# A change to a kernel

A Trainium2 kernel in Tile. Each change is traced through the code before it is run; then its result is given, and at the end why.

## The inputs

From the reference program:

~~~python
D_MODEL = 2048
BATCH = 1
SEQ = 512
DEPTH = 1
DEC_BATCH = 8
DEC_SEQ = 16
PAST_LEN = 512
CHUNK = 64
QBLOCK = 128
HEAD_DIM = 128
SB_HEADS = 6
BAND_HEADS = 6
MEM_HEADS = 4
SB_WIDTH = SB_HEADS * HEAD_DIM
BAND_WIDTH = BAND_HEADS * HEAD_DIM
MEM_WIDTH = MEM_HEADS * HEAD_DIM
N_MEM = 256
BAND_LEFT_CHUNKS = 8
BAND_ROWS = BAND_LEFT_CHUNKS * CHUNK
MAX_REL = 256
IN_WIDTH = 4 * SB_WIDTH + 4 * BAND_WIDTH + 2 * MEM_WIDTH + 3 * D_MODEL
RMS_EPS = 1e-6
NEG_INF = -1e30
kernel_name = "sandwich_gated_stickbreak_chunkband_stream_step"
_drawn_inputs = setup_inputs
def setup_inputs(seed: int = 0) -> dict:
    key = jax.random.key(seed)
    ks = jax.random.split(key, 24)
    nrm = lambda k, shape, scale: jax.random.normal(k, shape, jnp.float32) * scale
    band_rows = min(BAND_ROWS, PAST_LEN)
    return {
        'x_prompt': nrm(ks[0], (BATCH, SEQ, D_MODEL), 1.0),
        'x_sample': nrm(ks[1], (DEC_BATCH, DEC_SEQ, D_MODEL), 1.0),
        'cache_sb_k': nrm(ks[2], (DEPTH, DEC_BATCH, PAST_LEN, SB_HEADS, HEAD_DIM), 1.0),
        'cache_sb_v': nrm(ks[3], (DEPTH, DEC_BATCH, PAST_LEN, SB_HEADS, HEAD_DIM), 1.0),
        'cache_band_k': nrm(ks[4], (DEPTH, DEC_BATCH, band_rows, BAND_HEADS, HEAD_DIM), 1.0),
        'cache_band_v': nrm(ks[5], (DEPTH, DEC_BATCH, band_rows, BAND_HEADS, HEAD_DIM), 1.0),
        'cache_mem_k': nrm(ks[6], (DEPTH, DEC_BATCH, N_MEM, MEM_HEADS, HEAD_DIM), 1.0),
        'cache_mem_v': nrm(ks[7], (DEPTH, DEC_BATCH, N_MEM, MEM_HEADS, HEAD_DIM), 1.0),
        'mem_prompt': nrm(ks[8], (BATCH, N_MEM, D_MODEL), 1.0),
        'g_pre': 1.0 + nrm(ks[9], (DEPTH, D_MODEL), 0.02),
        'w_in': nrm(ks[10], (DEPTH, D_MODEL, IN_WIDTH), D_MODEL ** -0.5),
        'rel_bias': nrm(ks[11], (DEPTH, BAND_HEADS, 2 * MAX_REL + 1), 0.1),
        'g_mem': 1.0 + nrm(ks[12], (DEPTH, D_MODEL), 0.02),
        'w_mem_kv': nrm(ks[13], (DEPTH, D_MODEL, 2 * MEM_WIDTH), D_MODEL ** -0.5),
        'w_up_sb': nrm(ks[14], (DEPTH, SB_WIDTH, D_MODEL), SB_WIDTH ** -0.5),
        'w_up_band': nrm(ks[15], (DEPTH, BAND_WIDTH, D_MODEL), BAND_WIDTH ** -0.5),
        'w_up_mem': nrm(ks[16], (DEPTH, MEM_WIDTH, D_MODEL), MEM_WIDTH ** -0.5),
        'w_out': nrm(ks[17], (DEPTH, D_MODEL, D_MODEL), D_MODEL ** -0.5),
        'g_post': 1.0 + nrm(ks[18], (DEPTH, D_MODEL), 0.02),
    }
def setup_inputs(seed=0):
    import zlib
    import numpy as np
    out = dict(_drawn_inputs(seed))
    spreads = {}
    factors = {'rel_bias': 4.855, 'g_mem': 2.902, 'g_post': 4.021}
    for name, (base, spread) in spreads.items():
        noise = np.random.default_rng([zlib.crc32(name.encode()), seed]).standard_normal(out[name].shape)
        drawn = base * np.exp(spread * noise) if base else spread * noise
        out[name] = __import__('jax').numpy.asarray(drawn.astype(out[name].dtype))
    for name, factor in factors.items():
        out[name] = (out[name] * factor).astype(out[name].dtype)
    return out
~~~

## The kernel

This version passes the check below. Parts that the changes do not touch are left out, as marked.

~~~python
from contextlib import ExitStack
import concourse.bass as bass
import concourse.tile as tile
from concourse import mybir
from concourse.masks import make_identity
from concourse._compat import with_exitstack
F32 = mybir.dt.float32
F32R = mybir.dt.float32r
AF = mybir.ActivationFunctionType
ALU = mybir.AluOpType
AX = mybir.AxisListType
PSUM = bass.MemoryType.PSUM
DRAM = bass.MemoryType.DRAM
P = 128
D = 2048
KB = D // P
KH = KB // 2
TP = 512
NB = 8
TS = 16
NT = TP + NB * TS
HF = NT // 2
PAST = 512
NMEM = 256
REL = 256
EXT = 656
EPS = 1e-6
NEG = -1e30
SCALE = 128.0 ** -0.5
B = dict(wr=3, wh=4, wl=4, kc=2, kt=4, vc=8, b=2, e=2, raw=1, q=1, k=1, v=1, wt=1)
LATE = 4
FIRST = 4
C_SB, C_BD, C_MM, C_GATE = 0, 3072, 6144, 7168
# ... lines 34 to 41 left out
):
    nc = tc.nc
    PE, ACT, DVE, POOL, SP = nc.tensor, nc.scalar, nc.vector, nc.gpsimd, nc.sync
    KQ = SP
# ... lines 46 to 48 left out
    pw = ctx.enter_context(tc.tile_pool(name="pw", bufs=2))
    const = ctx.enter_context(tc.tile_pool(name="const", bufs=1))
    xs = ExitStack()
    xpool = xs.enter_context(tc.tile_pool(name="xpool", bufs=1, side="right"))
    dpool = ctx.enter_context(tc.tile_pool(name="dpool", bufs=1, space=DRAM))
    ident = const.tile([P, P], F32, name="ident")
    make_identity(nc, ident)
    msb = const.tile([P, P], F32, name="msb")
    nsb = const.tile([P, P], F32, name="nsb")
    xq = [[None, None], [None, None]]
    for i, j in ((0, 0), (1, 0), (0, 1), (1, 1)):
        xq[i][j] = tuple(xpool.tile([P, KH, HF], F32R, name=f"x{n}{i}{j}") for n in "hl")
    rext_d = dpool.tile([6, EXT], F32, name="rext_d")
    kv_d = dpool.tile([NMEM, 1024], F32, name="kv_d")
    osg_d = [dpool.tile([P, NT], F32, name=f"osg_d{i}") for i in range(16)]
    b12_d = dpool.tile([P, KH, HF], F32, name="b12_d")
    raw_d = [[dpool.tile([P, NT], F32, name=f"raw_d{n}_{h}") for h in range(6)] for n in range(4)]
    sig_d = [dpool.tile([P, NT], F32, name=f"sig_d{i}") for i in range(3 * KB)]
    def rows_of(prompt, sample, t):
        return prompt[t * P:(t + 1) * P] if t < 4 else sample
    def by_stream(ap):
        return ap.rearrange("p (a j i) -> p j a i", a=2, i=TS)
    def by_group(ap):
        return ap.rearrange("p (j a i) -> p j a i", a=2, i=TS)
    def split(hi, lo, src):
        ACT.copy(hi, src)
        DVE.tensor_tensor(lo, src, hi.bitcast(F32), op=ALU.subtract)
    class Slab:
        def __init__(self, tiles, step):
            self.tiles, self.step = tiles, step
        def __getitem__(self, at):
            return self.tiles[at[1] // self.step][:, at[1] % self.step]
    def parts_of(srcs, pool=None, bufs=None):
        hs, ls = [], []
        for src in srcs:
            shape = list(src.shape)
            wh = (pool or pw).tile(shape, F32R, tag="wh", name="wh", bufs=bufs or B["wh"])
            wl = (pool or pw).tile(shape, F32R, tag="wl", name="wl", bufs=bufs or B["wl"])
            split(wh, wl, src)
            hs.append(wh)
            ls.append(wl)
        step = srcs[0].shape[1]
        return Slab(hs, step), Slab(ls, step)
    def load_w(src, shape, pool=None, bufs=None):
        raw = pw.tile(shape, F32, tag="wr", name="wr", bufs=B["wr"])
        SP.dma_start(raw, src)
        step = 512 // shape[2]
        return parts_of([raw[:, k:min(k + step, shape[1])] for k in range(0, shape[1], step)], pool, bufs)
    def rms_scale(ss, pool, tag):
        t = pool.tile([P, 4], F32, tag=tag, name=tag)
        v, s, r, q = (t[:, i:i + 1] for i in range(4))
        DVE.tensor_scalar(v, ss, 1.0 / D, EPS, op0=ALU.mult, op1=ALU.add)
        ACT.activation(s, v, AF.Sqrt)
        DVE.reciprocal(r, s)
        DVE.tensor_tensor(q, r, r, op=ALU.mult)
        DVE.tensor_tensor(q, q, v, op=ALU.mult)
        DVE.tensor_scalar(q, q, -0.5, 1.5, op0=ALU.mult, op1=ALU.add)
        DVE.tensor_tensor(r, r, q, op=ALU.mult)
        return r
    def last_on(engine):
        return next(i for i in reversed(nc.cur_bb.bb.instructions) if i.engine == engine.engine)
    last_mm, back = None, False
    psx = ExitStack()
    ps_acc = psx.enter_context(tc.tile_pool(name="ps_acc", bufs=2, space=PSUM))
    ps_a = psx.enter_context(tc.tile_pool(name="ps_a", bufs=4, space=PSUM))
    def bank(name, own=False):
        return ps_a.tile([P, 512], F32, tag="ps" if own else "pa", name=name, bufs=1 if own else 3)
    def mm3(out, ah, al, bh, bl, start, stop):
        PE.matmul(out, ah, bh, start=start, stop=False)
        PE.matmul(out, ah, bl, start=False, stop=False)
        PE.matmul(out, al, bh, start=False, stop=stop)
    def proj(w, col, kn, src, acc, half=8, back=False):
        starts = range(0, kn, half)
        for i0, k0 in enumerate(reversed(starts) if back else starts):
            n = min(half, kn - k0)
            wh, wl = load_w(w[k0 * P:(k0 + n) * P, col:col + P].rearrange("(k p) c -> p k c", p=P), [P, n, P])
            for k in range(n):
                bh, bl = src(k0 + k)
                first, last = i0 == 0 and k == 0, i0 == len(starts) - 1 and k == n - 1
                for a, b, f, l in ((wh, bh, True, False), (wh, bl, False, False), (wl, bh, False, True)):
                    for s in range(2):
                        PE.matmul(acc[:, s, :HF], a[:, k], b[s],
                                  start=first and f, stop=last and l)
    def x_proj(col, acc):
        nonlocal last_mm, back
        with tc.issue_after(last_mm or last_on(PE)):
            proj(w_in, col, KB, x_src, acc, back=back)
        last_mm, back = last_on(PE), False
    def x_src(k):
        h, l = ([xq[k // KH][j][n][:, k % KH] for j in range(2)] for n in range(2))
        return h, l
    def new_acc():
        return ps_acc.tile([P, 2, 512], F32, tag="acc", name="acc")
    def halves(t):
        return t.rearrange("p (s n) -> p s n", s=2)
    with ExitStack() as m0:
        pm = m0.enter_context(tc.tile_pool(name="pm", bufs=1))
        rb = pm.tile([6, 2 * REL + 1], F32, name="rb")
        rext = pm.tile([6, EXT], F32, name="rext")
        def sumsq(xr):
            junk = pm.tile([P, D], F32, tag="junk", name="junk")
            ss = pm.tile([P, 1], F32, tag="ss", name="ss", bufs=2)
            ACT.activation(junk, xr, AF.Square, accum_out=ss)
            return ss
        def raw_rows():
            return pm.tile([P, D], F32, tag="xr", name="xr", bufs=4)
        gm = pm.tile([KB, P], F32, name="gm")
        SP.dma_start(gm, g_mem.rearrange("l (k p) -> (l k) p", p=P))
        grow = pm.tile([1, D], F32, name="grow")
        SP.dma_start(grow, g_pre[0:1, :])
        ones = pm.tile([1, P], F32, name="ones")
        POOL.memset(ones, 1.0)
        mem = [raw_rows() for _ in range(2)]
        def load_mem(q):
            for t in range(2):
                SP.dma_start(mem[t][:, q * 512:(q + 1) * 512], mem_prompt[0, t * P:(t + 1) * P, q * 512:(q + 1) * 512])
# ... lines 165 to 167 left out
        gT = pm.tile([P, KB], F32, name="gT")
        DVE.tensor_copy(gT, tp[:, :KB])
        mh = pm.tile([P, KB, NMEM], F32R, name="mh")
        ml = pm.tile([P, KB, NMEM], F32R, name="ml")
        def mem_blocks(k0):
            tp = bank("tp", k0 % 8 == 6).rearrange("p (k n) -> p k n", k=2)
            for kk in range(2):
                k = k0 + kk
                for t in range(2):
                    PE.transpose(tp[:, kk, t * P:(t + 1) * P], mem[t][:, k * P:(k + 1) * P], ident)
                g = gT[:, k:k + 1]
                ACT.activation(mh[:, k], tp[:, kk], AF.Copy, scale=g)
                DVE.scalar_tensor_tensor(ml[:, k], tp[:, kk], g, mh[:, k].bitcast(F32),
                                         op0=ALU.mult, op1=ALU.subtract)
        mtmp = pm.tile([P, P], F32, name="mtmp")
        POOL.memset(mtmp, 1.0)
        POOL.affine_select(mtmp, mtmp, pattern=[[-TS, NB], [-1, TS]], compare_op=ALU.is_gt,
                           fill=0.0, base=0, channel_multiplier=1)
        POOL.affine_select(mtmp, mtmp, pattern=[[TS, NB], [0, TS]], compare_op=ALU.is_ge,
                           fill=0.0, base=TS - 1, channel_multiplier=-1)
# ... lines 188 to 190 left out
        gbx = pm.tile([P, D], F32, name="gbx")
        mr = []
        def mem_rms():
            for t in range(2):
                mr.append(rms_scale(sumsq(mem[t]), pm, f"rsm{t}"))
        xrs = []
        def load_x(t):
            xrs.append(raw_rows())
            SP.dma_start(xrs[t], rows_of(x_p, x_s, t))
# ... lines 200 to 214 left out
        def load_bias():
            SP.dma_start(rb, rel_bias[0])
            DVE.tensor_copy(rext[:, 0:384], rb[:, 129:513])
            DVE.tensor_copy(rext[:, 384:EXT], rb[:, 512:513].to_broadcast([6, EXT - 384]))
            POOL.dma_start(rext_d, rext)
        extra = {}
        def spread_g():
            for n in range(4):
                t = bank("gb", n == 3)
                PE.matmul(t, ones, grow[:, n * 512:(n + 1) * 512], start=True, stop=True)
                ACT.copy(gbx[:, n * 512:(n + 1) * 512], t)
        for at, f in (*((0, lambda q=q: load_mem(q)) for q in range(1, 4)), (2, spread_g),
                      *((at, lambda t=t: load_x(t)) for t, at in enumerate((4, 5, 7, 8, 9))), (6, mem_rms),
                      *((at, lambda t=t: norm_x(t)) for t, at in enumerate((5, 6, 8, 9, 10))), (15, load_bias)):
            extra.setdefault(at, []).append(f)
        for cb in range(2):
            acc = new_acc()
# ... lines 232 to 243 left out
            kv = pm.tile([P, 2, 512], F32, tag="kv", name="kv")
# ... lines 245 to 248 left out
    stg = ctx.enter_context(tc.tile_pool(name="stg", bufs=3))
    def zero_padded(nkb):
        qm = pa.tile([P, 4, 64], F32, name=f"qm{nkb}")
        wTm = pa.tile([P, nkb, 4, 64], F32, name="wTm")
        for t in (qm, wTm):
            POOL.memset(t, 0.0)
        return qm, wTm
    def masked(t, lead):
        ap = t[:, 0, 0, 0:TS] if lead else t[:, 0, 0:TS]
        part = list(ap.ap[0])
        n = (lead or 1) * 4
        return bass.AP(tensor=ap.tensor, offset=ap.offset, ap=[part, [64, n], [48, 2], [1, TS]])
    def ext_ap(h, off, dims):
        t = rext_d[h:h + 1, off:off + 1]
        return bass.AP(tensor=t.tensor, offset=t.offset, ap=dims)
    def ins_of(x):
        return x.ins if hasattr(x, "ins") else x
    def interleave(*gens):
        gens = list(gens)
        while gens:
            for g in list(gens):
                try:
                    next(g)
                except StopIteration:
                    gens.remove(g)
    def loaded(n, h):
        t = pa.tile([P, NT], F32, tag=f"l{n}", name=f"l{n}")
        SP.dma_start(t, raw_d[n][h])
        return t
    def transposed(col, n, raw):
        if raw is not None:
            return loaded(n, raw)
        acc = new_acc()
        x_proj(col, acc)
        t = pa.tile([P, NT], F32, tag=f"l{n}", name=f"l{n}")
        ACT.copy(halves(t), acc[:, :, :HF])
        return t
    def head_q(col, need_new=True, raw=None):
        t = transposed(col, 0, raw)
        qs = t[:, TP:]
        qh = pa.tile([P, TP], F32R, tag="qh", name="qh", bufs=B["q"])
        ql = pa.tile([P, TP], F32R, tag="ql", name="ql", bufs=B["q"])
        split(qh, ql, t[:, :TP])
        qr = None
        if need_new:
            qr = pa.tile([P, P], F32, tag="qr", name="qr")
            ACT.copy(by_group(qr), by_stream(qs))
        DVE.tensor_copy(masked(qm, 0), by_stream(qs))
        return qh, ql, qr
    def natural_new(src, outs, name):
        new = pa.tile([P, P], F32, tag=name, name=name)
        t1 = bank("t1")
        PE.transpose(t1[:, :P], src[:, TP:], ident)
        ACT.copy(new, t1[:, :P])
        POOL.dma_start(outs, new)
        return new
    def head_k(col, outp, outs, raw):
        kr = transposed(col, 1, raw)
        kh = pa.tile([P, TP], F32R, tag="kh", name="kh", bufs=B["k"])
        kl = pa.tile([P, TP], F32R, tag="kl", name="kl", bufs=B["k"])
        split(kh, kl, kr[:, :TP])
        nat = pa.tile([P, TP], F32, tag="nat", name="natk")
        DVE.transpose(nat, kr[:, :TP])
        for a in range(4):
            KQ.dma_start(outp[:, 32 * a:32 * a + 32].rearrange("(c i) j -> i c j", i=32),
                         nat[32 * a:32 * a + 32].rearrange("p (c j) -> p c j", j=32))
        natural_new(kr, outs, "kn")
        kn = pa.tile([P, P], F32, tag="knT", name="knT")
        ACT.copy(kn, kr[:, TP:])
        return kn, kh, kl
    def head_v(col, outp, outs, raw):
        vt = transposed(col, 2, raw)
        nat = pa.tile([P, 4, P], F32, tag="nat", name="nat")
        t0 = bank("t0")
        for t in range(4):
            PE.transpose(t0[:, t * P:(t + 1) * P], vt[:, t * P:(t + 1) * P], ident)
        DVE.tensor_copy(nat, t0.rearrange("p (t n) -> p t n", t=4))
        POOL.dma_start(outp.rearrange("(t p) e -> p t e", p=P), nat)
        vn = natural_new(vt, outs, "vn")
        vh = pa.tile([P, 4, P], F32R, tag="vh", name="vh", bufs=B["v"])
        vl = pa.tile([P, 4, P], F32R, tag="vl", name="vl", bufs=B["v"])
        split(vh, vl, nat)
        return vn, vh, vl
    def head_g(col, raw=None):
        sg = stg.tile([P, NT], F32, tag="sig", name="sg")
        if raw is not None:
            SP.dma_start(sg, raw_d[3][raw])
            return sg
        acc = new_acc()
        x_proj(col, acc)
        ACT.activation(halves(sg), acc[:, :, :HF], AF.Sigmoid)
        DVE.tensor_tensor(halves(sg), acc[:, :, :HF], halves(sg), op=ALU.mult)
        return sg
    def w_tiles():
        return (pa.tile([P, 1024], F32R, tag="wth", name="wth", bufs=B["wt"]), pa.tile([P, 1024], F32R, tag="wtl", name="wtl", bufs=B["wt"]))
    def causal_prompt(q, k, v, sg, kind, strip):
        qh, ql, kh, kl, vh, vl = *q, *k, *v
        for pair in (1, 0):
            nkb = 2 * pair + 2
            wth, wtl = (t.rearrange("p (k n) -> p k n", n=256) for t in w_tiles())
            POOL.memset(wth[:, nkb - 1, 0:P].bitcast(F32), 0.0)
            POOL.memset(wtl[:, nkb - 1, 0:P].bitcast(F32), 0.0)
            for ql_ in (1, 0):
                qb = 2 * pair + ql_
                nk = (qb + 1) * P
                n = max(256, nk)
                c = slice(qb * P, (qb + 1) * P)
                s = bank("s")
                mm3(s[:, :n], qh[:, c], ql[:, c], kh[:, :n], kl[:, :n], True, True)
                b = pa.tile([P, NT], F32, tag="b", name="b", bufs=B["b"])
                if kind == "sb":
                    e = pa.tile([P, NT], F32, tag="e", name="e", bufs=B["e"])
                    ACT.activation(b[:, :nk], s[:, :nk], AF.Sigmoid, scale=SCALE)
                    ACT.activation(e[:, :nk], s[:, :nk], AF.Sigmoid, scale=-SCALE)
                    for t, f in ((b, 0.0), (e, 1.0)):
                        POOL.affine_select(t[:, nk - P:nk], t[:, nk - P:nk], pattern=[[-1, P]],
                                           compare_op=ALU.is_gt, fill=f, base=0, channel_multiplier=1)
                    stick(b, e, nk)
                else:
                    DVE.scalar_tensor_tensor(b[:, :nk], s[:, :nk], SCALE, strip[:, 0:nk][:, ::-1],
                                             op0=ALU.mult, op1=ALU.add)
                    softmax(b[:, :nk], b[:, :nk])
                yield
                tp = bank("tp")
                for kb in range(qb + 1):
                    PE.transpose(tp[:, kb * P:(kb + 1) * P], b[:, kb * P:(kb + 1) * P], ident)
                cc = slice(ql_ * P, (ql_ + 1) * P)
                split(wth[:, :qb + 1, cc], wtl[:, :qb + 1, cc], tp[:, :nk].rearrange("p (k n) -> p k n", n=P))
                yield
            o = bank("o")
            for kb in range(nkb):
                mm3(o[:, :256], vh[:, kb], vl[:, kb], wth[:, kb], wtl[:, kb], kb == 0, kb == nkb - 1)
            c = slice(pair * 256, pair * 256 + 256)
            DVE.tensor_tensor(sg[:, c], o[:, :256], sg[:, c], op=ALU.mult)
            yield
    def stick(b, e, n):
        DVE.tensor_tensor_scan(e[:, 0:n][:, ::-1], e[:, 0:n][:, ::-1], e[:, 0:n][:, ::-1], 1.0,
                               op0=ALU.mult, op1=ALU.bypass)
        DVE.tensor_tensor(b[:, 0:n - 1], b[:, 0:n - 1], e[:, 1:n], op=ALU.mult)
    def softmax(p, s, scale=1.0):
        t = pa.tile([P, 3], F32, tag="sm", name="sm", bufs=4)
        DVE.tensor_reduce(t[:, 0:1], s, op=ALU.max, axis=AX.X, negate=True)
        if scale != 1.0:
            DVE.tensor_scalar(t[:, 0:1], t[:, 0:1], scale, None, op0=ALU.mult)
        ACT.activation(p, s, AF.Exp, bias=t[:, 0:1], scale=scale, accum_out=t[:, 1:2])
        DVE.reciprocal(t[:, 2:3], t[:, 1:2])
        DVE.tensor_scalar(p, p, t[:, 2:3], None, op0=ALU.mult)
    def mem_prompt_att(q, k, v, sg):
        qh, ql, kh, kl, vh, vl = *q, *k, *v
        wth, wtl = (t.rearrange("p (k n) -> p k n", n=512) for t in w_tiles())
        for qb in range(4):
            c = slice(qb * P, (qb + 1) * P)
            s = bank("s")
            mm3(s[:, :NMEM], qh[:, c], ql[:, c], kh, kl, True, True)
            b = pa.tile([P, NT], F32, tag="b", name="b", bufs=B["b"])[:, :NMEM]
            softmax(b, s[:, :NMEM], SCALE)
            yield
            tp = bank("tp")
            for kb in range(2):
                PE.transpose(tp[:, kb * P:(kb + 1) * P], b[:, kb * P:(kb + 1) * P], ident)
            split(wth[:, :, c], wtl[:, :, c], tp[:, :NMEM].rearrange("p (k n) -> p k n", n=P))
            yield
        o = bank("o")
        for kb in range(2):
            mm3(o, vh[:, kb], vl[:, kb], wth[:, kb], wtl[:, kb], kb == 0, kb == 1)
        DVE.tensor_tensor(sg[:, :TP], o, sg[:, :TP], op=ALU.mult)
    def sample_att(ck, cv, qr, kr, vn, sg, kind, strips):
        nkb = ck.shape[1] // P
        nc_ = nkb * P
        new = kind != "mm"
        vcs = {}
        def load_v(b):
            t = pa.tile([P, 4, P], F32, tag="vc", name="vc", bufs=B["vc"])[:, :nkb]
            SP.dma_start(t, cv[b].rearrange("(k p) e -> p k e", p=P))
            return t
        def load_k(b):
            t = pa.tile([P, 32, 32], F32, tag="kc", name="kc", bufs=B["kc"])[:, :2 * nc_ // 32]
            for a in range(4):
                SP.dma_start(t[32 * a:32 * a + 32],
                             ck[b:b + 2, :, 32 * a:32 * a + 32].rearrange("b (c j) i -> j (b c) i", j=32))
            return t.rearrange("p c i -> p (c i)")
        s = bank("s", True)
        for par in range(2):
            kts = []
            for j in range(0, 4, 2):
                kc = load_k(4 * par + j)
                for h in range(2):
                    kt = pa.tile([P, TP], F32, tag="kt", name="kt", bufs=B["kt"])[:, :nc_]
                    DVE.transpose(kt, kc[:, h * nc_:(h + 1) * nc_])
                    kts.append(kt)
                    yield
            def score(j):
                return PE.matmul(s[32 * j:32 * j + 32, :nc_], qm[:, j, par * 32:par * 32 + 32], kts[j],
                                 start=par == 0, stop=par == 1, tile_position=(0, 32 * j))
            with tc.issue_after(ins_of(score(3))):
                for j in range(3):
                    score(j)
            yield
        at = "b" if kind == "sb" else "e"
        b = pa.tile([P, NT], F32, tag=at, name=at, bufs=B[at])[:, :NT if new else nc_]
        if new:
            s2 = bank("s2")
            PE.matmul(s2[:, :P], qr, kr, start=True, stop=True)
        if kind == "sb":
            e = pa.tile([P, NT], F32, tag="e", name="e", bufs=B["e"])
            for src, c in ((s, slice(0, TP)), (s2[:, :P], slice(TP, NT))):
                ACT.activation(b[:, c], src, AF.Sigmoid, scale=SCALE)
                ACT.activation(e[:, c], src, AF.Sigmoid, scale=-SCALE)
            POOL.tensor_tensor(b[:, TP:], b[:, TP:], msb, op=ALU.mult)
            DVE.tensor_tensor(e[:, TP:], e[:, TP:], nsb, op=ALU.max)
            stick(b, e, NT)
        elif kind == "bd":
            for src, c, st in ((s, slice(0, TP), strips[0]), (s2[:, :P], slice(TP, NT), strips[1])):
                DVE.scalar_tensor_tensor(b[:, c], src, SCALE, st[:, ::-1], op0=ALU.mult, op1=ALU.add)
            softmax(b, b)
        else:
            softmax(b[:, :nc_], s[:, :nc_], SCALE)
        yield
        for b_ in range(NB):
            vcs[b_] = load_v(b_)
        tp = bank("tp")
        for kb in range(nkb):
            PE.transpose(tp[:, kb * P:(kb + 1) * P], b[:, kb * P:(kb + 1) * P], ident)
        ACT.copy(masked(wTm, nkb), tp[:, :nc_].rearrange("p (j a i) -> p j a i", a=2, i=TS))
        o = bank("o")
        if new:
            t2 = bank("t2")
            PE.transpose(t2[:, :P], b[:, TP:], ident)
            wn = pa.tile([P, P], F32, tag="wn", name="wn")
            DVE.tensor_copy(wn, t2[:, :P])
        yield
        steps = [(par, kb) for par in range(2) for kb in range(nkb)]
        if new:
            steps = ["new"] + steps
        for i, st in enumerate(steps):
            for j in range(4):
                if st == "new":
                    l, r = wn[:, 32 * j:32 * j + 32], vn
                else:
                    par, kb = st
                    l, r = wTm[:, kb, j, par * 32:par * 32 + 32], vcs[4 * par + j][:, kb]
                PE.matmul(o[32 * j:32 * j + 32, :P], l, r, start=i == 0, stop=i == len(steps) - 1,
                          tile_position=(0, 32 * j))
        on = pa.tile([P, P], F32, tag="on", name="on")
        ACT.copy(on, o[:, :P])
        yield
        t3 = bank("t3")
        PE.transpose(t3[:, :P], on, ident)
        sv = by_stream(sg[:, TP:])
        DVE.tensor_tensor(sv, by_group(t3[:, :P]), sv, op=ALU.mult)
    def spill(osg, i):
        POOL.dma_start(osg_d[i], osg)
    def tokens(t):
        return t.rearrange("l b t h e -> (l b t) h e")
    def causal_head(i):
        kind, h, c0 = ("sb", i, C_SB) if i < 6 else ("bd", i - 6, C_BD)
        ck, cv = ((cache_sb_k, cache_sb_v), (cache_band_k, cache_band_v))[i // 6]
        kp, vp, ks, vs = ((sbk_p, sbv_p, sbk_s, sbv_s), (bdk_p, bdv_p, bdk_s, bdv_s))[i // 6]
        strip, strips = None, None
        if kind == "bd":
            strip = pa.tile([P, 512], F32, tag="strip", name="strip")
            SP.dma_start(strip, ext_ap(h, 0, [[1, P], [1, 512]]))
            st1 = pa.tile([P, 512], F32, tag="st1", name="st1")
            for bb in range(NB):
                SP.dma_start(st1[bb * TS:(bb + 1) * TS], ext_ap(h, 128, [[1, TS], [1, 512]]))
            st2 = pa.tile([P, P], F32, tag="st2", name="st2")
            st3 = pa.tile([P, P], F32, tag="st3", name="st3")
            for bb in range(NB):
                SP.dma_start(st3[bb * TS:(bb + 1) * TS], ext_ap(h, 112, [[1, TS], [0, NB], [1, TS]]))
            with tc.issue_after(last_on(POOL)):
                POOL.memset(strip[0:64, 0:64], NEG)
                for base, cm, step in ((TS - P, 1, TS), (P - 1, -1, -TS)):
                    POOL.affine_select(st3, st3, pattern=[[step, NB], [0, TS]], compare_op=ALU.is_ge,
                                       fill=NEG, base=base, channel_multiplier=cm)
                POOL.tensor_copy(st2.rearrange("p (a j i) -> p a j i", a=2, i=TS),
                                 st3.rearrange("p (j a i) -> p a j i", a=2, i=TS))
            strips = (st1, st2)
        raw = h if kind == "bd" else None
        sg = head_g(c0 + 2304 + h * P, raw)
        vn, vh, vl = head_v(c0 + 1536 + h * P, tokens(vp)[:, h], tokens(vs)[:, h], raw)
        qh, ql, qr = head_q(c0 + h * P, True, raw)
        kr, kh, kl = head_k(c0 + 768 + h * P, tokens(kp)[:, h], tokens(ks)[:, h], raw)
        interleave(
            causal_prompt((qh, ql), (kh, kl), (vh, vl), sg, kind, strip),
            sample_att(ck[0, :, :, h], cv[0, :, :, h], qr, kr, vn, sg, kind, strips))
        spill(sg, i)
    def mem_head(h):
        vn = pa.tile([P, 4, P], F32, tag="nat", name="vnm")[:, :2]
        kn = pa.tile([P, NT], F32, tag="l1", name="knm")[:, :NMEM].rearrange("p (t e) -> p t e", t=2)
        for t, o in ((kn, 0), (vn, 512)):
            SP.dma_start(t, kv_d[:, o + h * P:o + (h + 1) * P].rearrange("(t p) e -> p t e", p=P))
        vh = pa.tile([P, 4, P], F32R, tag="vh", name="vh", bufs=B["v"])[:, :2]
        vl = pa.tile([P, 4, P], F32R, tag="vl", name="vl", bufs=B["v"])[:, :2]
        split(vh, vl, vn)
        qh, ql, _ = head_q(C_MM + h * P, need_new=False)
        sg = head_g(C_MM + 512 + h * P)
        tp = bank("tp")
        for t in range(2):
            PE.transpose(tp[:, t * P:(t + 1) * P], kn[:, t], ident)
        kh = pa.tile([P, TP], F32R, tag="kh", name="kh", bufs=B["k"])[:, :NMEM]
        kl = pa.tile([P, TP], F32R, tag="kl", name="kl", bufs=B["k"])[:, :NMEM]
        split(kh, kl, tp[:, :NMEM])
        interleave(
            mem_prompt_att((qh, ql), (kh, kl), (vh, vl), sg),
            sample_att(cache_mem_k[0, :, :, h], cache_mem_v[0, :, :, h], None, None, None, sg, "mm", None))
        spill(sg, 12 + h)
    b11, b12, b21, b22 = xq[0][0], xq[0][1], xq[1][0], xq[1][1]
    gs = ExitStack()
    tpool = gs.enter_context(tc.tile_pool(name="tpool", bufs=1, reuse_waits="tile"))
    def operand(n, pool):
        return tuple(pool.tile([P, KH, HF], F32R, name=f"t{c}{n}") for c in "hl")
    def put_sig(i, sig):
        ACT.dma_start(sig_d[i], sig)
    def gate(i):
        acc = new_acc()
        x_proj(C_GATE + i * P, acc)
        sig = stg.tile([P, NT], F32, tag="sig", name="sig")
        ACT.activation(halves(sig), acc[:, :, :HF], AF.Sigmoid)
        put_sig(i, sig)
    t2, t1 = operand(2, tpool), operand(1, tpool)
    tpool2 = gs.enter_context(tc.tile_pool(name="tpool2", bufs=1, reuse_waits="tile"))
    t3, t4 = b12, operand(4, tpool2)
    sw = gs.enter_context(tc.tile_pool(name="sw", bufs=1, reuse_waits="tile"))
    def staged(slab):
        if slab:
            return sw.tile([P, 2, HF], F32, tag="wr2", name="r3", bufs=B["wr"])
        return sw.tile([P, 2, HF], F32, tag="rx", name="rx")
    def sums(k):
        r2, r1, r4 = (sw.tile([P, 2, HF], F32, tag="ws", name="rs", bufs=3) for _ in range(3))
        r3 = staged(k < 6)
        ks = slice(k, k + 2)
        for eng, t, q in ((DVE, r1, b11), (POOL, r2, b22), (DVE, r3, b12), (POOL, r4, b21)):
            eng.tensor_tensor(t, q[0][:, ks].bitcast(F32), q[1][:, ks].bitcast(F32), op=ALU.add)
        POOL.dma_start(b12_d[:, ks], r3)
        for eng, t, x, y in ((POOL, r1, r3, r1), (POOL, r3, r2, r3), (POOL, r2, r2, r1), (DVE, r4, r4, r2)):
            eng.tensor_tensor(t, x, y, op=ALU.subtract)
        for t, r in ((t1, r1), (t2, r2), (t4, r4)):
            split(t[0][:, ks], t[1][:, ks], r)
        return lambda: split(t3[0][:, ks], t3[1][:, ks], r3)
    third = []
    for i in range(FIRST):
        gate(i)
        third.append(sums(2 * i))
    def load_quads(col, places=(0, 1, 0, 1)):
        raws = []
        for h in range(2):
            for c in range(2):
                pool, n = ((pw, "wr"), (sw, "wr2"))[places[2 * h + c]]
                t = pool.tile([P, 4, 2 * P], F32, tag=n, name=n, bufs=B["wr"])
                r = (h * KH + c * 4) * P
                SP.dma_start(t, w_in[r:r + 4 * P, col:col + 2 * P].rearrange("(k p) c -> p k c", p=P))
                raws.append(t)
        return [[[raws[2 * h + c][:, :, b * P:(b + 1) * P] for c in range(2)] for h in range(2)] for b in range(2)]
    def pieces(t):
        return [t[:, 4 * c:4 * c + 4] for c in range(2)]
    def block_pair(col, put, first=False, last=False):
        (a11, a12), (a21, a22) = load_quads(col, (0, 0, 0, 1) if first else (0, 1, 0, 1))
        def comb(eng, a, b, op):
            t = sw.tile([P, KH, P], F32, tag="ws", name="ws", bufs=3)
            for c, o in enumerate(pieces(t)):
                eng.tensor_tensor(o, a[c], b[c], op=op)
            return pieces(t)
        def product(bank_, w, x, first):
            wh, wl = parts_of(w)
            for k in range(KH):
                for n, (a, b) in enumerate(((wh, x[0]), (wh, x[1]), (wl, x[0]))):
                    PE.matmul(bank_, a[:, k], b[:, k], start=first and k == 0 and n == 0, stop=k == KH - 1 and n == 2,
                              skip_group_check=not first)
        def half(own=False):
            return bank("q", own)[:, :HF]
        o0, o1 = (stg.tile([P, NT], F32, tag="sig", name="sig") for _ in range(2))
        lo, hi = slice(0, HF), slice(HF, NT)
        def add(t, q):
            DVE.tensor_tensor(t, t, q, op=ALU.add)
# ... lines 623 to 627 left out
        ACT.copy(o0[:, lo], qa)
        product(qb, a12, b21, True)
        add(o0[:, lo], qb)
        if first:
            for f in third:
                f()
        product(qa, s2, t2, False)
        ACT.copy(o0[:, hi], qa)
        if last:
            product(qa, s3, t3, False)
            ACT.copy(o1[:, hi], qa)
            for k in range(0, KH, 2):
                r = staged(k % 4 == 0)
                SP.dma_start(r, b12_d[:, k:k + 2])
                split(b12[0][:, k:k + 2], b12[1][:, k:k + 2], r)
        qc = half()
        product(qc, s1, t1, True)
        if last:
            add(o1[:, hi], qc)
        else:
            ACT.copy(o1[:, hi], qc)
        s4 = s2
        for a, b in zip(a12, s2):
            POOL.tensor_tensor(b, a, b, op=ALU.subtract)
        if not last:
            product(qa, s3, t3, False)
            add(o1[:, hi], qa)
        product(qc, s4, b22, False)
        add(o0[:, hi], qc)
        put(0, o0, None)
        product(qa, a22, t4, False)
        put(1, o1, qa)
    def put_gate(i):
        def put(n, t, q):
            if q is None:
                ACT.activation(t, t, AF.Sigmoid)
            else:
                ACT.activation(t[:, HF:], t[:, HF:], AF.Sigmoid)
                ACT.activation(t[:, :HF], q, AF.Sigmoid)
            put_sig(i + n, t)
        return put
    def put_raw(n, h):
        def put(b, t, q):
            if q is not None:
                ACT.copy(t[:, :HF], q)
            if n == 3:
                u = sw.tile([P, NT], F32, tag="sl", name="sl")
                ACT.activation(u, t, AF.Sigmoid)
                POOL.tensor_tensor(u, u, t, op=ALU.mult)
                t = u
            POOL.dma_start(raw_d[n][h + b], t)
        return put
    pairs = [(C_BD + 768 * n + h * P, put_raw(n, h)) for n in range(4) for h in range(0, 6, 2)]
    pairs += [(C_GATE + i * P, put_gate(i)) for i in range(FIRST, 3 * KB, 2)]
    for n, (col, put) in enumerate(pairs):
        block_pair(col, put, n == 0, n == len(pairs) - 1)
    gs.close()
    back = True
    with tc.tile_pool(name="att", bufs=1, reuse_waits="tile") as pa:
        qm, wTm = zero_padded(4)
        for h in (0, 6, 1, 12, 7, 2, 8, 3, 13, 9, 4, 5, 14, 10, 15, 11):
            if h < 12:
                causal_head(h)
            else:
                mem_head(h - 12)
    xs.close()
    br = ExitStack()
    po = br.enter_context(tc.tile_pool(name="osgp", bufs=6, side="right", reuse_waits="tile"))
    pm = br.enter_context(tc.tile_pool(name="mraw", bufs=1, side="right", reuse_waits="tile"))
    merged = pm.tile([P, KB, NT], F32, name="merged")
    branches = ((w_up_sb, 6, 0, 0), (w_up_mem, 4, 12, 2 * KB), (w_up_band, 6, 6, KB))
    parts, mark = {}, None
    def load_o(i):
        r = po.tile([P, NT], F32, tag="or", name="or", bufs=2)
        SP.dma_start(r, osg_d[i])
        hh = po.tile([P, NT], F32R, tag="oh", name="oh")
        ll = po.tile([P, NT], F32R, tag="ol", name="ol")
        split(hh, ll, r)
        return hh, ll
    def o_src(k):
        return [[t[:, j * HF:(j + 1) * HF] for j in range(2)] for t in parts[k]]
    def up(i):
# ... lines 710 to 712 left out
        if j == 0:
            for h in range(nh):
                parts[h] = load_o(i0 + h)
                if i == 0:
                    mark = last_on(SP)
        acc = new_acc()
        with tc.issue_after(mark if i > 1 else last_mm):
            proj(w_up[0], j * P, nh, o_src, acc)
        sig = po.tile([P, NT], F32, tag="sig", name="sig", bufs=3)
        with tc.issue_after(mark):
            SP.dma_start(sig, sig_d[g0 + j])
        if i < KB:
            DVE.tensor_tensor(halves(merged[:, j]), acc[:, :, :HF], halves(sig), op=ALU.mult)
        else:
            DVE.tensor_tensor(halves(sig), acc[:, :, :HF], halves(sig), op=ALU.mult)
            POOL.tensor_tensor(merged[:, j], merged[:, j], sig, op=ALU.add)
    for i in range(3 * KB):
        up(i)
    gparts = [None] * KB
    early = ExitStack()
    for at, ks in ((ctx, range(KH, KB, 2)), (early, range(0, KH, 2))):
        pool = at.enter_context(tc.tile_pool(name=f"gpool{ks[0]}", bufs=1, reuse_waits="tile"))
        for k in ks:
            t = [pool.tile([P, 2, NT], F32R, name=f"g{c}{k}") for c in "hl"]
            gparts[k:k + 2] = [[u[:, n] for u in t] for n in range(2)]
    for j in range(KB):
        split(*gparts[j], merged[:, j])
    br.close()
    psx.close()
    py = ctx.enter_context(tc.tile_pool(name="py", bufs=1, side="right", reuse_waits="tile"))
    ps_y = ctx.enter_context(tc.tile_pool(name="ps_y", bufs=8, space=PSUM, reuse_waits="tile"))
    gpb = py.tile([P, D], F32, name="gpb")
    SP.dma_start(gpb, g_post[0:1, :].to_broadcast([P, D]))
    POOL.tensor_scalar(gpb, gpb, -0.5, None, op0=ALU.mult)
    yt = [py.tile([P, D], F32, name=f"yt{t}") for t in range(5)]
    ssq = py.tile([P, 5, 4], F32, name="ssq")
    part = py.tile([P, 5], F32, name="part")
    for cb in range(4):
        cs = slice(cb * 512, (cb + 1) * 512)
        accs = [ps_y.tile([P, 512], F32, tag="ya", name="ya") for _ in range(5)]
        def w_slab(k0, *where):
            return load_w(w_o[k0 * P:(k0 + 2) * P, cs].rearrange("(k p) c -> p k c", p=P), [P, 2, 512], *where)
        def mm(t, k0, wh, wl):
            c = slice(t * P, (t + 1) * P)
            for kk in range(2):
                k = k0 + kk
                gh, gl = (g[:, c] for g in gparts[k])
                mm3(accs[t], gh, gl, wh[:, kk], wl[:, kk], k == 0, k == KB - 1)
        def square(t):
            sq = py.tile([P, 512], F32, tag="sq2", name="sq2", bufs=1)
            ACT.activation(sq, accs[t], AF.Square, scale=D ** -0.5, accum_out=ssq[:, t, cb:cb + 1])
        def scale(t):
            DVE.tensor_tensor(yt[t][:, cs], accs[t], gpb[:, cs], op=ALU.mult)
# ... lines 766 to 776 left out
        px = ctx.enter_context(tc.tile_pool(name="px", bufs=1, reuse_waits="tile"))
        slabs = [(k0, *w_slab(k0, py, 2 * LATE)) for k0 in range(KB - 2 * late, KB, 2)]
        xres = []
        for t in (4, 0, 1, 2, 3):
            x = px.tile([P, D], F32, name=f"xres{t}")
# ... lines 782 to 785 left out
        for t, x in zip((4, 0, 1, 2, 3), xres):
# ... lines 787 to 790 left out
            n = py.tile([P, 4], F32, tag="n", name="n", bufs=2)
# ... lines 792 to 803 left out
_INS = ['x_prompt', 'x_sample', 'cache_sb_k', 'cache_sb_v', 'cache_band_k', 'cache_band_v',
        'cache_mem_k', 'cache_mem_v', 'mem_prompt', 'g_pre', 'w_in', 'rel_bias', 'g_mem',
        'w_mem_kv', 'w_up_sb', 'w_up_band', 'w_up_mem', 'w_out', 'g_post']
_OUTS = [(1, 512, 2048), (8, 16, 2048)] + [(1, 1, 512, 6, 128)] * 4 + [(1, 1, 256, 4, 128)] * 2 \
    + [(1, 8, 16, 6, 128)] * 4
def kernel(**inputs):
# ... lines 810 to 814 left out
    for name in _INS:
        a = np.ascontiguousarray(inputs[name])
        arrays[f"in_{name}_dram"] = a
        args.append(nc.dram_tensor(f"in_{name}_dram", a.shape, mybir.dt.from_np(a.dtype), kind="ExternalInput").ap())
    for i, shape in enumerate(_OUTS):
        args.append(nc.dram_tensor(f"out_{i}_dram", shape, F32, kind="ExternalOutput").ap())
# ... lines 821 to 825 left out
~~~

## The check

Each version is built for the chip and then run in the instruction-level simulator with its race detector on. The run must end, and the outputs must be finite and agree with the reference within bounds. A version can fail by a data race, a semaphore race, a deadlock, NaN or inf, wrong values, a read of memory that it has not written, or a refusal by the build. The simulator fills memory that was never written with NaN and refuses most reads of bytes that still belong to an earlier tile. Tile gives a tile its slot at its first write; tiles of one tag take their slots in the order in which the code first writes them, while other ready work may be reordered; a deadlock over slots is found when the kernel is built. The race detector takes semaphore waits and drains, with what follows from them, as order. Queue order serves between TensorE's matmuls and transposes, except in the row-tile case below; on another engine it does not order a compute instruction's write after an earlier compute instruction's read, whatever the distance. It also counts as data races, when nothing orders them, two engines on one PSUM bank and 32-partition quadrant, reads included; two matmuls from different row tiles of one tiling mode into one bank and quadrant; and two Pool instructions in which different Q7 cores both read or both write the same 16 partitions, the cores being counted from each operand's start partition. A wait on an engine's compute instruction covers its earlier compute instructions. Most reads of SBUF or PSUM bytes last written under another tensor's name are refused, padding included.

## Change 1, to the kernel above

~~~diff
--- before.py
+++ after.py
@@ -283,52 +283,6 @@
         t = pa.tile([P, NT], F32, tag=f"l{n}", name=f"l{n}")
         ACT.copy(halves(t), acc[:, :, :HF])
         return t
-    def head_q(col, need_new=True, raw=None):
-        t = transposed(col, 0, raw)
-        qs = t[:, TP:]
-        qh = pa.tile([P, TP], F32R, tag="qh", name="qh", bufs=B["q"])
-        ql = pa.tile([P, TP], F32R, tag="ql", name="ql", bufs=B["q"])
-        split(qh, ql, t[:, :TP])
-        qr = None
-        if need_new:
-            qr = pa.tile([P, P], F32, tag="qr", name="qr")
-            ACT.copy(by_group(qr), by_stream(qs))
-        DVE.tensor_copy(masked(qm, 0), by_stream(qs))
-        return qh, ql, qr
-    def natural_new(src, outs, name):
-        new = pa.tile([P, P], F32, tag=name, name=name)
-        t1 = bank("t1")
-        PE.transpose(t1[:, :P], src[:, TP:], ident)
-        ACT.copy(new, t1[:, :P])
-        POOL.dma_start(outs, new)
-        return new
-    def head_k(col, outp, outs, raw):
-        kr = transposed(col, 1, raw)
-        kh = pa.tile([P, TP], F32R, tag="kh", name="kh", bufs=B["k"])
-        kl = pa.tile([P, TP], F32R, tag="kl", name="kl", bufs=B["k"])
-        split(kh, kl, kr[:, :TP])
-        nat = pa.tile([P, TP], F32, tag="nat", name="natk")
-        DVE.transpose(nat, kr[:, :TP])
-        for a in range(4):
-            KQ.dma_start(outp[:, 32 * a:32 * a + 32].rearrange("(c i) j -> i c j", i=32),
-                         nat[32 * a:32 * a + 32].rearrange("p (c j) -> p c j", j=32))
-        natural_new(kr, outs, "kn")
-        kn = pa.tile([P, P], F32, tag="knT", name="knT")
-        ACT.copy(kn, kr[:, TP:])
-        return kn, kh, kl
-    def head_v(col, outp, outs, raw):
-        vt = transposed(col, 2, raw)
-        nat = pa.tile([P, 4, P], F32, tag="nat", name="nat")
-        t0 = bank("t0")
-        for t in range(4):
-            PE.transpose(t0[:, t * P:(t + 1) * P], vt[:, t * P:(t + 1) * P], ident)
-        DVE.tensor_copy(nat, t0.rearrange("p (t n) -> p t n", t=4))
-        POOL.dma_start(outp.rearrange("(t p) e -> p t e", p=P), nat)
-        vn = natural_new(vt, outs, "vn")
-        vh = pa.tile([P, 4, P], F32R, tag="vh", name="vh", bufs=B["v"])
-        vl = pa.tile([P, 4, P], F32R, tag="vl", name="vl", bufs=B["v"])
-        split(vh, vl, nat)
-        return vn, vh, vl
     def head_g(col, raw=None):
         sg = stg.tile([P, NT], F32, tag="sig", name="sg")
         if raw is not None:
@@ -339,6 +293,29 @@
         ACT.activation(halves(sg), acc[:, :, :HF], AF.Sigmoid)
         DVE.tensor_tensor(halves(sg), acc[:, :, :HF], halves(sg), op=ALU.mult)
         return sg
+    def split_q(t, need_new=True):
+        qh = pa.tile([P, TP], F32R, tag="qh", name="qh")
+        ql = pa.tile([P, TP], F32R, tag="ql", name="ql")
+        split(qh, ql, t[:, :TP])
+        qr = None
+        if need_new:
+            qr = pa.tile([P, P], F32, tag="qr", name="qr")
+            ACT.copy(by_group(qr), by_stream(t[:, TP:]))
+        DVE.tensor_copy(masked(qm, 0), by_stream(t[:, TP:]))
+        return qh, ql, qr
+    def natural_new(src, outs, name):
+        new = pa.tile([P, P], F32, tag=name, name=name, bufs=2)
+        t1 = bank("t1")
+        PE.transpose(t1[:, :P], src[:, TP:], ident)
+        ACT.copy(new, t1[:, :P])
+        POOL.dma_start(outs, new)
+        return new
+    def split_v(nat):
+        vh = pa.tile([P, 4, P], F32R, tag="vh", name="vh")
+        vl = pa.tile([P, 4, P], F32R, tag="vl", name="vl")
+        n = nat.shape[1]
+        split(vh[:, :n], vl[:, :n], nat)
+        return vh, vl
     def w_tiles():
         return (pa.tile([P, 1024], F32R, tag="wth", name="wth", bufs=B["wt"]), pa.tile([P, 1024], F32R, tag="wtl", name="wtl", bufs=B["wt"]))
     def causal_prompt(q, k, v, sg, kind, strip):
@@ -412,15 +389,10 @@
         for kb in range(2):
             mm3(o, vh[:, kb], vl[:, kb], wth[:, kb], wtl[:, kb], kb == 0, kb == 1)
         DVE.tensor_tensor(sg[:, :TP], o, sg[:, :TP], op=ALU.mult)
-    def sample_att(ck, cv, qr, kr, vn, sg, kind, strips):
+    def sample_score(ck, qr, kr, kind, strips, left):
         nkb = ck.shape[1] // P
         nc_ = nkb * P
         new = kind != "mm"
-        vcs = {}
-        def load_v(b):
-            t = pa.tile([P, 4, P], F32, tag="vc", name="vc", bufs=B["vc"])[:, :nkb]
-            SP.dma_start(t, cv[b].rearrange("(k p) e -> p k e", p=P))
-            return t
         def load_k(b):
             t = pa.tile([P, 32, 32], F32, tag="kc", name="kc", bufs=B["kc"])[:, :2 * nc_ // 32]
             for a in range(4):
@@ -463,9 +435,16 @@
             softmax(b, b)
         else:
             softmax(b[:, :nc_], s[:, :nc_], SCALE)
-        yield
+        left.append(b)
+    def sample_out(cv, vn, sg, left, i):
+        nkb = cv.shape[1] // P
+        nc_ = nkb * P
+        new = vn is not None
+        b, vcs = left[0], []
         for b_ in range(NB):
-            vcs[b_] = load_v(b_)
+            t = pa.tile([P, 4, P], F32, tag="vc", name="vc", bufs=B["vc"])[:, :nkb]
+            SP.dma_start(t, cv[b_].rearrange("(k p) e -> p k e", p=P))
+            vcs.append(t)
         tp = bank("tp")
         for kb in range(nkb):
             PE.transpose(tp[:, kb * P:(kb + 1) * P], b[:, kb * P:(kb + 1) * P], ident)
@@ -496,14 +475,13 @@
         PE.transpose(t3[:, :P], on, ident)
         sv = by_stream(sg[:, TP:])
         DVE.tensor_tensor(sv, by_group(t3[:, :P]), sv, op=ALU.mult)
-    def spill(osg, i):
-        POOL.dma_start(osg_d[i], osg)
+        POOL.dma_start(osg_d[i], sg)
     def tokens(t):
         return t.rearrange("l b t h e -> (l b t) h e")
     def causal_head(i):
         kind, h, c0 = ("sb", i, C_SB) if i < 6 else ("bd", i - 6, C_BD)
         ck, cv = ((cache_sb_k, cache_sb_v), (cache_band_k, cache_band_v))[i // 6]
-        kp, vp, ks, vs = ((sbk_p, sbv_p, sbk_s, sbv_s), (bdk_p, bdv_p, bdk_s, bdv_s))[i // 6]
+        kp, vp, ks, vs = (tokens(t)[:, h] for t in ((sbk_p, sbv_p, sbk_s, sbv_s), (bdk_p, bdv_p, bdk_s, bdv_s))[i // 6])
         strip, strips = None, None
         if kind == "bd":
             strip = pa.tile([P, 512], F32, tag="strip", name="strip")
@@ -525,33 +503,52 @@
             strips = (st1, st2)
         raw = h if kind == "bd" else None
         sg = head_g(c0 + 2304 + h * P, raw)
-        vn, vh, vl = head_v(c0 + 1536 + h * P, tokens(vp)[:, h], tokens(vs)[:, h], raw)
-        qh, ql, qr = head_q(c0 + h * P, True, raw)
-        kr, kh, kl = head_k(c0 + 768 + h * P, tokens(kp)[:, h], tokens(ks)[:, h], raw)
-        interleave(
-            causal_prompt((qh, ql), (kh, kl), (vh, vl), sg, kind, strip),
-            sample_att(ck[0, :, :, h], cv[0, :, :, h], qr, kr, vn, sg, kind, strips))
-        spill(sg, i)
+        vt = transposed(c0 + 1536 + h * P, 2, raw)
+        nat = pa.tile([P, 4, P], F32, tag="nat", name="nat")
+        t0 = bank("t0")
+        for t in range(4):
+            PE.transpose(t0[:, t * P:(t + 1) * P], vt[:, t * P:(t + 1) * P], ident)
+        DVE.tensor_copy(nat, t0.rearrange("p (t n) -> p t n", t=4))
+        POOL.dma_start(vp.rearrange("(t p) e -> p t e", p=P), nat)
+        vn = natural_new(vt, vs, "vn")
+        qt = transposed(c0 + h * P, 0, raw)
+        kt = transposed(c0 + 768 + h * P, 1, raw)
+        v = split_v(nat)
+        qh, ql, qr = split_q(qt)
+        kh = pa.tile([P, TP], F32R, tag="kh", name="kh")
+        kl = pa.tile([P, TP], F32R, tag="kl", name="kl")
+        split(kh, kl, kt[:, :TP])
+        nat = pa.tile([P, TP], F32, tag="nat", name="natk")
+        DVE.transpose(nat, kt[:, :TP])
+        for a in range(4):
+            SP.dma_start(kp[:, 32 * a:32 * a + 32].rearrange("(c i) j -> i c j", i=32),
+                         nat[32 * a:32 * a + 32].rearrange("p (c j) -> p c j", j=32))
+        natural_new(kt, ks, "kn")
+        kn = pa.tile([P, P], F32, tag="knT", name="knT")
+        ACT.copy(kn, kt[:, TP:])
+        left = []
+        return (causal_prompt((qh, ql), (kh, kl), v, sg, kind, strip),
+                sample_score(ck[0, :, :, h], qr, kn, kind, strips, left),
+                sample_out(cv[0, :, :, h], vn, sg, left, i))
     def mem_head(h):
         vn = pa.tile([P, 4, P], F32, tag="nat", name="vnm")[:, :2]
         kn = pa.tile([P, NT], F32, tag="l1", name="knm")[:, :NMEM].rearrange("p (t e) -> p t e", t=2)
         for t, o in ((kn, 0), (vn, 512)):
             SP.dma_start(t, kv_d[:, o + h * P:o + (h + 1) * P].rearrange("(t p) e -> p t e", p=P))
-        vh = pa.tile([P, 4, P], F32R, tag="vh", name="vh", bufs=B["v"])[:, :2]
-        vl = pa.tile([P, 4, P], F32R, tag="vl", name="vl", bufs=B["v"])[:, :2]
-        split(vh, vl, vn)
-        qh, ql, _ = head_q(C_MM + h * P, need_new=False)
+        qt = transposed(C_MM + h * P, 0, None)
         sg = head_g(C_MM + 512 + h * P)
         tp = bank("tp")
         for t in range(2):
             PE.transpose(tp[:, t * P:(t + 1) * P], kn[:, t], ident)
-        kh = pa.tile([P, TP], F32R, tag="kh", name="kh", bufs=B["k"])[:, :NMEM]
-        kl = pa.tile([P, TP], F32R, tag="kl", name="kl", bufs=B["k"])[:, :NMEM]
+        vh, vl = split_v(vn)
+        qh, ql, _ = split_q(qt, False)
+        kh = pa.tile([P, TP], F32R, tag="kh", name="kh")[:, :NMEM]
+        kl = pa.tile([P, TP], F32R, tag="kl", name="kl")[:, :NMEM]
         split(kh, kl, tp[:, :NMEM])
-        interleave(
-            mem_prompt_att((qh, ql), (kh, kl), (vh, vl), sg),
-            sample_att(cache_mem_k[0, :, :, h], cache_mem_v[0, :, :, h], None, None, None, sg, "mm", None))
-        spill(sg, 12 + h)
+        left = []
+        return (mem_prompt_att((qh, ql), (kh, kl), (vh, vl), sg),
+                sample_score(cache_mem_k[0, :, :, h], None, None, "mm", None, left),
+                sample_out(cache_mem_v[0, :, :, h], None, sg, left, 12 + h))
     b11, b12, b21, b22 = xq[0][0], xq[0][1], xq[1][0], xq[1][1]
     gs = ExitStack()
     tpool = gs.enter_context(tc.tile_pool(name="tpool", bufs=1, reuse_waits="tile"))
@@ -685,11 +682,12 @@
     back = True
     with tc.tile_pool(name="att", bufs=1, reuse_waits="tile") as pa:
         qm, wTm = zero_padded(4)
+        rest = iter(())
         for h in (0, 6, 1, 12, 7, 2, 8, 3, 13, 9, 4, 5, 14, 10, 15, 11):
-            if h < 12:
-                causal_head(h)
-            else:
-                mem_head(h - 12)
+            prompt, score, out = causal_head(h) if h < 12 else mem_head(h - 12)
+            interleave(rest, prompt, score)
+            rest = out
+        interleave(rest)
     xs.close()
     br = ExitStack()
     po = br.enter_context(tc.tile_pool(name="osgp", bufs=6, side="right", reuse_waits="tile"))
~~~

### Trace

1. The hunks, in order.
 - Hunk 1 removes `head_q`, `head_k` and `head_v`, and moves `natural_new`.
 - Hunk 2 adds `split_q` (tags `qh`, `ql`, `qr`, and tile `qm`), `natural_new` with `bufs=2` (tags `vn`, `kn`), and `split_v` (tags `vh`, `vl`).
 - Hunk 3 cuts `sample_att`: `sample_score(ck, ..., left)` keeps `kc`, `kt`, bank `s`, tags `b`/`e`.
 - Hunk 4 has `left.append(b)` end that generator. `sample_out` takes `vc`, `wTm`, `wn`, `on` and banks `tp`, `o`, `t2`, `t3`.
 - Hunk 5 puts the store to `osg_d[i]` at the end of `sample_out`; `tokens` is applied earlier.
 - Hunk 6 inlines the head setup, projecting q and k before the splits. `causal_head` and `mem_head` return three generators.
 - Hunk 7 runs `interleave(rest, prompt, score)`, where `rest` is the previous head's `sample_out`, and a final `interleave(rest)`.

2. Python plumbing. The first `rest = iter(())` raises StopIteration at once and is removed. `sample_out` is a generator, so `left[0]` is read only at its first `next`, in the following head's interleave. By then the earlier `interleave` has emptied all its generators, so `left.append(b)` has run. `sample_score` still holds yields. The last head, 11, has its `rest` drained by `interleave(rest)` inside the `with ... as pa` block, before the pool closes.

3. Can the sample probability tile lose its slot before the deferred read? Tags `b` and `e` have 2 slots.
 - `sample_score` yields 4 times per `par` in the `kt` loop and once after the scores, so 10 in all. Its eleventh `next` allocates `b`.
 - `causal_prompt` yields 2 x 2 + 1 = 5 per pair, 10 in all, and its eleventh `next` only ends. In round 11 the prompt comes before the score, and its last `b` and `e` were requested earlier, in round 8.
 - No prompt tile therefore follows the sample tile within its own head. `mem_prompt_att` has 8 yields and ends in round 9, also before round 11.
 - The following setup requests neither tag. Round 1 then runs `rest` first: `PE.transpose(tp[...], b[...])` and `PE.transpose(t2[:, :P], b[:, TP:], ident)` both stand before its first yield, ahead of the next prompt's `b`.
 - Every reader precedes in code the write that would need that slot, so no wait points forward.

4. Does a new head's `vn` displace the old one? Head 6's setup writes its `vn` while head 0's is still to be read in `l, r = wn[...], vn`. With `bufs=2` both live. Head 1's setup follows head 6's interleave, in which `rest` of head 0 finished in round 3. Two slots match two live tiles. A memory head uses `nat` for its values and passes None, giving `new = False`.

5. The `sig` tag has 3 slots. Head n's `sg` stays live through head n+1's interleave, while n+1 has its own; head n+2's is requested afterwards. At most 2 are live. `prompt` writes `sg[:, :TP]` in its own interleave, and `sv` is written before `POOL.dma_start(osg_d[i], sg)`. All 640 columns thus precede the store, and Tile derives the waits from those accesses.

6. Single-slot tags in the reordered setup. `nat` for v is read by the `vp` DMA and `split_v(nat)`, both ahead of `DVE.transpose(nat, kt[:, :TP])` on the second `nat`. Tags `l0`, `l1` and `l2` are read only in setup. `qh`, `kh`, `vh`, `qr`, `knT` and the strips are consumed by this head's `prompt` and `score`, neither deferred. `qm` is rewritten in setup after the previous scores were emitted. In `mem_head`, `knm` takes `l1` and is transposed before `kh` is split.

7. `wTm` and `vc`. `ACT.copy(masked(wTm, nkb), ...)` of one head comes in round 1, and its matmuls in round 2; the next copy is a head later. The zeros outside the mask remain. The 8 `vc` tiles fill 8 slots and are read in round 2 before any other request. For memory, `nkb = 256 // 128 = 2` gives blocks 0 and 1 only.

8. PSUM. Tag `pa` has 3 banks. Although `o = bank("o")` precedes `t2`, `o` is first written in round 2, after `tp` and `t2` have been read. Prompt banks start and end between two yields. The `ps` bank `s` lives from the first `score(3)` to round 11, and no deferred code requests it. Column tiles at `(0, 32 * j)` are used with full 128-row operands, so there are no differing row tiles in `o`. The Trainium skill's PSUM page says different engines must be kept apart by bank and quadrant; here a bank passes between engines only through tile dependencies.

9. Order edges. With the old spill gone from its place, does `tc.issue_after(last_on(POOL))` point to something unsafe? It names an already emitted Pool instruction from the previous interleave, hence a backward edge. The q, v and k projections keep their order behind `last_mm`. The strip tiles carry their own dependencies, whichever Pool instruction is named.

10. Shapes and memory. `split_v` on a `[P, 2, P]` input writes `vh[:, :2]`, and `mem_prompt_att` reads `kb` 0 and 1. `causal_prompt` unpacks `*v` as a pair. The engines and operand patterns of the moved instructions are unchanged.

11. Space. Two extra 512-byte slots add 1,024 B. Printed totals: `xpool` 81,920, `pw` 28,672, `const` 1,536, `stg` 7,680, and `att` about 87,680. That makes about 207,488 B against about 212,992 usable by the Trainium skill's SBUF page, leaving some 5.4 KiB.

12. Weighing. The riskiest new access is the next head's read of `left[0]` from a 2-slot tag. It is closed by the 10-yield count and by `rest` standing first in `interleave(rest, prompt, score)`. `vn` is closed by `bufs=2`. No printed line leads to a stale read, a cyclic wait or a lost dependency. The small remaining risk lies in scheduling and the unprinted lines. The forecast is that the version passes.

Verdict before the run: it passes the check (chance of passing: 89 in 100).

### Result

The version produced NaN or inf.

~~~text
NonfiniteError: osg_d0_83 has 81920 nan elements, 100%
~~~

## Trying a fix

The message says that all 81,920 elements of `osg_d0_83`, the 128 x 640 scratch tile `osg_d[0]`, are NaN, which is memory never written. `sample_out` takes the head's number as `i`, but its own `for i, st in enumerate(steps)` rebinds that name before `POOL.dma_start(osg_d[i], sg)`. A causal head has 1 + 2 x 4 = 9 steps and stores to `osg_d[8]`; a memory head has 2 x 2 = 4 and stores to `osg_d[3]`. Head 0's result lands in `osg_d[8]`, and `load_o(0)` reads an unwritten tile. Moving the store out of `spill` into the generator set this off. A repair must keep the head's number until the store; renaming the step counter, in the loop and in the `start` and `stop` tests, does so where the name is lost.

~~~diff
--- before.py
+++ after.py
@@ -460,5 +460,5 @@
         if new:
             steps = ["new"] + steps
-        for i, st in enumerate(steps):
+        for n, st in enumerate(steps):
             for j in range(4):
                 if st == "new":
@@ -467,5 +467,5 @@
                     par, kb = st
                     l, r = wTm[:, kb, j, par * 32:par * 32 + 32], vcs[4 * par + j][:, kb]
-                PE.matmul(o[32 * j:32 * j + 32, :P], l, r, start=i == 0, stop=i == len(steps) - 1,
+                PE.matmul(o[32 * j:32 * j + 32, :P], l, r, start=n == 0, stop=n == len(steps) - 1,
                           tile_position=(0, 32 * j))
         on = pa.tile([P, P], F32, tag="on", name="on")
~~~

With the counter named `n`, which nothing else in `sample_out` uses, each of the 16 heads stores once, to its own `osg_d` tile, and every tile that `load_o` reads is written. The accumulation flags keep their values, and no tile, slot or byte is added. The other printed loops rebind no parameter that is still needed. The remaining risk is a race or a wrong value in the deferred overlap that the NaN hid; the slot counts speak against it. Chance of passing: 91 in 100.

The patched version passed the check.

The run confirms that the head's number was being lost: with the step counter renamed, all sixteen stores reach their own buffers and the outputs agree with the reference; the patched version was not run on a chip. The patch cures the fault, adds no order and gives up nothing of the change. The printed lines show no other place to mend. The two edits depend on each other and form one repair.

## Why change 1 failed

The deciding rule is Python's name binding: a `for` target with the name of a parameter is the same local variable, and it keeps its last value after the loop. It comes from the language, not from the chip.

The earlier kernel had the same loop in `sample_att`, but its store stood in `spill(osg, i)`, with `i` passed by `causal_head` or `12 + h` by `mem_head`. By the code a chip would be harmed too: heads would be lost and unwritten DRAM read (not run).

The trace in hindsight. Step 5 stopped short. It quoted `POOL.dma_start(osg_d[i], sg)` and argued that all 640 columns of `sg` precede the store, but took the destination index for the head without following `i`. Step 2, which checked the Python plumbing, looked at generator order and `left[0]`, not at the names inside the moved body. Step 10 compared shapes and called the engines and operand patterns of the moved instructions unchanged, without asking which tensor the moved store names.

The printed context was enough, since the loop stands in the body of the former `sample_att`, between the parameter list that gained `i` and the new store. Asking who writes `osg_d[0]` before `SP.dma_start(r, osg_d[i])` in `load_o` would have found no writer.

Step 12 named the `b` tile as the riskiest access, and so missed the destination. It also placed the remaining risk in scheduling and the unprinted lines, while the fault stands in printed ones, and its forecast of a pass was wrong. Its sentence that no printed line leads to a lost dependency was false too: the load of `osg_d[0]` no longer had a store to depend on. The slot arguments hold on recount: 10 yields in `sample_score`, `rest` ending in round 3, and 87,680 B for `att`. The patched version passes with those parts unchanged.

To carry over. When a statement is moved into a function that already has loops, follow each name it uses from the parameter list to its new line, since a loop variable of the same name rebinds it. For a moved store, list which destination each call writes and match that against the later loads.
